# A change to a kernel

A Trainium2 kernel in raw Bass. Each change is traced through the code before it is run; then its result is given, and at the end why.

## The inputs

From the reference program:

~~~python
D_MODEL = 1024
BATCH = 1
SEQ = 256
DEPTH = 1
MEM_LEN = 256
D_MIX = D_MODEL
SSD_DIM = D_MIX // 2
SSD_HEAD_DIM = 64
SSD_HEADS = SSD_DIM // SSD_HEAD_DIM
SSD_GROUPS = 2
SSD_STATE = 64
CONV_K = 4
CHUNK = 128
SB_DIM = D_MIX - SSD_DIM
SB_HEAD_DIM = 64
SB_HEADS = SB_DIM // SB_HEAD_DIM
Q_BLOCK = 128
XA_HEADS = 4
XA_HEAD_DIM = 128
XA_DIM = XA_HEADS * XA_HEAD_DIM
D_FF = 4 * D_MODEL
EPS = 1e-5
GN = SSD_GROUPS * SSD_STATE
CONV_DIM = SSD_DIM + 2 * GN
IN_DIM = SSD_DIM + CONV_DIM + SSD_HEADS + 3 * SB_DIM
DEPTH_2 = 2
N_MIXERS = 2
N_CONV_LAYERS = (DEPTH_2 + N_MIXERS - 1) // N_MIXERS
N_NSA_LAYERS = DEPTH_2 // N_MIXERS
CONV_WIDTH = 31
N_HEADS = 16
HEAD_DIM = 64
N_KV = 4
GROUP = N_HEADS // N_KV
ROT_DIM = HEAD_DIM // 4
ROPE_THETA = 500000.0
CMP_LEN = 32
CMP_STRIDE = 16
CMP_HIDDEN = 256
SEL_LEN = 64
SEL_TOPK = 16
WINDOW = 512
D_FF_2 = 2816
FFN_CONV_WIDTH = 3
EPS_2 = 1e-6
PROJ_SIZES = (N_HEADS * HEAD_DIM,) + (N_KV * HEAD_DIM,) * 6 + (3 * N_HEADS,)
def setup_inputs(seed=0):
    out = dict(first_inputs(seed))
    for name, value in second_inputs(seed + 1).items():
        if name != "x":
            out[name + "_2"] = value
    return out
def setup_inputs(seed=0):
    import zlib
    import numpy as np
    out = dict(_drawn_inputs(seed))
    spreads = {}
    factors = {'conv_b': 3.416,
     'ssd_norm_g': 4.237,
     'sb_norm_g': 4.076,
     'norm_xa_g': 8.0,
     'norm_mem_g': 8.0,
     'norm_ff_g': 3.09,
     'conv_b_pw1_2': 3.88,
     'conv_ln_b_2': 4.075,
     'nsa_q_norm_2': 8.0,
     'nsa_kc_norm_2': 8.0,
     'nsa_ks_norm_2': 8.0,
     'nsa_kw_norm_2': 8.0,
     'nsa_pe_k_2': 8.0,
     'ffn_b_dw_2': 4.377}
    for name, (base, spread) in spreads.items():
        noise = np.random.default_rng([zlib.crc32(name.encode()), seed]).standard_normal(out[name].shape)
        drawn = base * np.exp(spread * noise) if base else spread * noise
        out[name] = __import__('jax').numpy.asarray(drawn.astype(out[name].dtype))
    for name, factor in factors.items():
        out[name] = (out[name] * factor).astype(out[name].dtype)
    return out
~~~

## The kernel

This version passes the check below. Parts that the changes do not touch are left out, as marked.

~~~python
from contextlib import ExitStack
import numpy as np
import concourse.bass as bass
from concourse import mybir
P = 128
T = 256
TT = T // P
D = 1024
KD = D // P
CH = 1024
RAW = 6
SPL = 4
# ... lines 13 to 19 left out
PE_TAPS = 12
N_CMP = (T - 32) // 16 + 1
EPS1, EPS2 = 1e-5, 1e-6
MASKED = -float(2 ** 100)
F32 = mybir.dt.float32
F32R = mybir.dt.float32r
ALU = mybir.AluOpType
ACT = mybir.ActivationFunctionType
AX = mybir.AxisListType.X
LAYERS = [("xbc", 6), ("q", 4), ("k", 4), ("z", 4), ("v", 4), ("mem_k", 4), ("mem_v", 4), ("w_out", 8),
          ("xq", 4), ("xo", 4), ("ff", 2 * FF_TILES), ("pw1", 16), ("pw2", 8), ("ffn0", 3 * UP_TILES),
          ("nsa_kc", 2), ("nsa_vc", 2), ("nsa_ks", 2), ("nsa_kw", 2), ("nsa_q", 2),
          ("ck_w1", 4), ("cv_w1", 4), ("nsa_q2", 6), ("nsa_v", 4), ("nsa_out", 8), ("ffn1", 3 * UP_TILES)]
START = {}
_n = 0
for _name, _count in LAYERS:
    START[_name] = _n
    _n += _count
N_CHUNKS = _n
VECTORS = [("mix_g", 8), ("conv_w", 24), ("conv_b", 6), ("d_skip", 4), ("ssd_g", 4), ("sb_g", 4), ("xa_g", 8),
           ("mem_g", 8), ("ff_g", 8), ("final_g", 8), ("mix2_g", 16), ("ffn2_g", 16), ("b_pw1", 16),
           ("w_dw", 8 * CONV_W), ("b_dw", 8), ("ln_g", 8), ("ln_b", 8), ("b_pw2", 8),
           ("q_g", 1), ("kc_g", 1), ("ks_g", 1), ("kw_g", 1), ("fconv", 2 * UP_TILES * 4),
           ("pe_k", 16), ("pe_v", 16), ("dt_bias", 8), ("a_log", 8)]
VCOL = {}
_n = 0
for _name, _count in VECTORS:
    VCOL[_name] = _n
    _n += _count
N_VEC = _n
CONSTS = [("ident", 128), ("neg_ones", 128), ("neg_upto", 128), ("tri", 128), ("strict", 128),
          ("block_ones", 128), ("rope", 128), ("neg_causal", 128), ("cmp_neg", 32), ("cmp_01", 32),
          ("v_mask", 128), ("cos", T), ("sin", T)]
CCOL = {}
_n = 0
for _name, _count in CONSTS:
    CCOL[_name] = _n
    _n += _count
N_CONST = _n
SMALLS = [("w_dt", 8 * 8), ("w_gate", 8 * 48), ("ck_w2", 2 * P), ("cv_w2", 2 * P)]
SCOL = {}
_n = 0
for _name, _count in SMALLS:
    SCOL[_name] = _n
    _n += _count
N_SMALL = _n
NORMS = ["mix", "mem", "ssd", "sb", "xa", "ff", "final", "mix2_0", "ln", "ffn2_0", "mix2_1", "ffn2_1"]
NORM = {n: i for i, n in enumerate(NORMS)}
NORM_DIM = {"ssd": 512, "sb": 512}
SQ_COUNT = {"ssd": 4, "sb": 4}
SQ_BASE = {}
_n = 0
for _name in NORMS:
    SQ_BASE[_name] = _n
    _n += SQ_COUNT.get(_name, 8)
PREPS = ["mix", "xa", "ff", "mix2_0", "ffn2_0", "mix2_1", "ffn2_1"]
PREP = {n: i for i, n in enumerate(PREPS)}
GAIN = {"mix": "mix_g", "xa": "xa_g", "ff": "ff_g", "mix2_0": "mix2_g", "mix2_1": "mix2_g",
        "ffn2_0": "ffn2_g", "ffn2_1": "ffn2_g"}
GY_BASE = {"mem": 0, "mixer": 8, "pw2": 16}
Y_BASE = {"mem": 0, "mixer": 8, "xa": 16, "pw2": 20, "nsa": 28}
SUMMED = ["mem", "xa", "ff", "ffn2_0", "ffn2_1"]
UPTO = 99
def program(nc, x_d, mem_d, stream_d, vec_d, const_d, small_d, out_d):
    stack = ExitStack()
    with stack:
        def sb(name, shape, dt=F32, where=stack):
            return where.enter_context(nc.sbuf_tensor(name, shape, dt))
        sems = {}
        def sem(name):
            if name not in sems:
                sems[name] = stack.enter_context(nc.semaphore(name))
            return sems[name]
        X = sb("X", [P, KD, T])
        G = sb("G", [P, KD, T])
        GY = sb("GY", [P, KD, T])
        SQ = sb("SQ", [P, KD, T])
        XH, XL = sb("XH", [P, KD, T], F32R), sb("XL", [P, KD, T], F32R)
        YH, YL = sb("YH", [P, KD, T], F32R), sb("YL", [P, KD, T], F32R)
        WR = sb("WR", [P, RAW, CH])
        WH, WL = sb("WH", [P, SPL, CH], F32R), sb("WL", [P, SPL, CH], F32R)
        VEC = sb("VEC", [P, N_VEC])
        CON = sb("CON", [P, N_CONST])
        SML = sb("SML", [P, N_SMALL])
        LNV = sb("LNV", [P, T])
        RS = sb("RS", [P, T])
        RS2 = sb("RS2", [P, T])
        SSUM = sb("SSUM", [P, T])
        ONES = sb("ONES", [P, P])
        EPS = sb("EPS", [P, 2])
        RST = sb("RST", [P, TT])
        def group(specs):
            inner = ExitStack()
            got = {n: sb(n, s, dt, inner) for n, s, dt in specs}
            inner.close()
            return got
        A = group([("XP", [P, 6, T + 4], F32), ("CV", [P, 6, T], F32), ("XB", [P, 6, T], F32),
                   ("ZT", [P, 4, T], F32), ("QT", [P, 4, T], F32), ("KT", [P, 2, 4, T], F32),
                   ("V", [P, TT, 512], F32), ("MEM", [P, KD, T], F32),
                   ("MK", [P, 4, T], F32), ("MV", [P, TT, 512], F32),
                   ("DTR", [P, TT, 8], F32), ("DT", [P, TT, 8], F32), ("DTE", [P, TT, 8], F32), ("AN", [P, TT, 8], F32),
                   ("EAL", [P, 8], F32), ("ABC", [P, TT, 8, P], F32), ("MM0", [P, 8, P], F32),
                   ("BT", [P, P], F32),
                   ("CBM", [P, 4, P], F32), ("ACL", [P, 3, 8], F32), ("DS", [P, 8], F32), ("DSX", [P, 12], F32)])
        XP, CV, XB, ZT, QT, KT, V, MEM = (A[n] for n in ("XP", "CV", "XB", "ZT", "QT", "KT", "V", "MEM"))
        MK, MV, DTR, DT, DTE, AN, EAL = (A[n] for n in ("MK", "MV", "DTR", "DT", "DTE", "AN", "EAL"))
        ABC, BT = (A[n] for n in ("ABC", "BT"))
        CE = SQ[:, 4:6, :].rearrange("p k (h l) -> p (k h) l", h=2)
        MM = (A["MM0"], ABC[:, 1])
        SEG = (CV[:, 0:4, :].rearrange("p k (h l) -> p (k h) l", h=2),
               XP.rearrange("p k t -> p (k t)")[:, 0:1024].rearrange("p (h l) -> p h l", h=8))
        EA = ABC[:, 0]
        XC = MEM[:, 4:8, :].rearrange("p k t -> p (k t)").rearrange("p (a n) -> p a n", a=2)
        XCD = CV[:, 4:6, :].rearrange("p k t -> p (k t)")
        CBM, ACL, DS, DSX = (A[n] for n in ("CBM", "ACL", "DS", "DSX"))
        ST = SQ[:, 7]
        SBE = MEM[:, 0:4, :].rearrange("p k t -> p (k t)").rearrange("p (a n) -> p a n", a=2)
        SBP = MEM[:, 4:8, :].rearrange("p k t -> p (k t)").rearrange("p (a n) -> p a n", a=2)
        SBW = CV[:, 0:4, :].rearrange("p k t -> p (k t)").rearrange("p (a n) -> p a n", a=2)
        OS = QT
        B = group([("SG", [P, 2, T], F32), ("AT", [P, 2, T], F32), ("UP", [P, KD, T + CONV_W - 1], F32),
                   ("CX", [P, KD, T], F32), ("CB", [P, 2, T], F32), ("MU", [P, T], F32),
                   ("DG", [P, 2, PE_TAPS, P], F32)])
# ... lines 143 to 164 left out
        gy_ready, yh_ready, yl_ready = sem("gy_ready"), sem("yh_ready"), sem("yl_ready")
        sq_ready, nps_ready, rstd_ready = sem("sq_ready"), sem("nps_ready"), sem("rstd_ready")
        dve_chain, act_chain, pool_chain = sem("dve_chain"), sem("act_chain"), sem("pool_chain")
        def vec(name, i=0):
            return VEC[:, VCOL[name] + i:VCOL[name] + i + 1]
# ... lines 170 to 174 left out
        last_chunk = min(N_CHUNKS, {1: START["w_out"] + 8, 2: START["ff"], 3: START["pw1"], 4: START["ffn0"],
# ... lines 176 to 178 left out
        for name, count in [("xbc", 6), ("q", 4), ("k", 4), ("z", 4), ("v", 2), ("mem_k", 4), ("mem_v", 2),
                            ("w_out", 8), ("xq", 4), ("xo", 8), ("ff", FF_TILES), ("pw1", 16), ("pw2", 8),
# ... lines 181 to 184 left out
        def ff_up(j):
            return START["ff"] + (0 if j == 0 else 2 * j - 1)
        def ff_down(j):
            return START["ff"] + (2 * j + 2 if j < FF_TILES - 1 else 2 * FF_TILES - 1)
# ... lines 189 to 253 left out
        SC, PC = (GY[:, i:i + 2, :].rearrange("p k (a n) -> p (k a) n", n=16) for i in (0, 2))
        HREP = GY[:, 4:6, :].rearrange("p s (h m) -> p s h m", h=2)
        OT = GY[:, 6:8, :].rearrange("p s (t f) -> p s t f", t=2)
        HE = GY[:, 6:8, :]
# ... lines 258 to 422 left out
        def act_nsa(act, ch, sp, rstd):
# ... lines 424 to 434 left out
            act.preload_act_table_set("natural_log_exp_and_others")
            sp.to(START["nsa_kc"] + 1 + AHEAD)
            rstd("mix2_1", RS)
# ... lines 438 to 498 left out
        def dve_nsa(dve, ch, sp, used, scaled, rstd_done):
            link = ch.link
            link(dve.tensor_scalar(GQ8[:, 0:1], vec("q_g"), 0.125, None, ALU.mult))
            link(dve.tensor_copy(IDR[:, :], con("ident")))
            dve.tensor_copy(NCR[:, :], con("neg_causal")).then_inc(sem("consts_rounded"), 1)
            rstd_done("mix2_1")
# ... lines 505 to 508 left out
            def normed(n):
                dve.wait_ge(sem("hrs_done"), n + 1)
                x = KN[:, n % 2] if n < 4 else QN[:, n - 4]
                g = vec("ks_g") if n < 2 else vec("kw_g") if n < 4 else GQ8[:, 0:1]
# ... lines 513 to 616 left out
            for s_ in range(2):
                for e in range(2):
                    h, g = slice(64 * e, 64 * e + 64), 2 * s_ + e
                    dve.scalar_tensor_tensor(KB[h, s_, 16 * e:16 * e + N_CMP], KC[h, 15 * g:15 * g + 15], vec("kc_g")[h],
# ... lines 621 to 705 left out
        def _(sp):
# ... lines 707 to 711 left out
            for c in range(1, RAW):
                sp.dma_start(WR[:, c], stream_d[c]).then_inc(raw_loaded[c], 16)
                if c == 2:
                    sp.dma_start(MEM[:], mem_d).then_inc(sem("mem_loaded"), 16)
# ... lines 716 to 734 left out
        def _(pe):
# ... lines 736 to 749 left out
                                skip_group_check=True)
                if k == n - 1:
                    ins.then_inc(nps_ready, 1)
            def sum_squares(name):
                for k in range(SQ_COUNT.get(name, 8)):
                    sum_square(name, k)
            def summed_squares(name):
                pe.wait_ge(sem("ssum_ready"), SUMMED.index(name) + 1)
                pe.matmul(mis[:, 0, 0:T], ONES[:, :], SSUM[:, :], start=True, stop=True,
                          skip_group_check=True).then_inc(nps_ready, 1)
            def rstd_columns(out, name):
                pe.wait_ge(rstd_ready, NORM[name] + 1)
                for tt in range(TT):
                    ins = pe.matmul(out[:, tt:tt + 1], RS[:, tt * P:tt * P + P], con("ident", 0, 1), start=True, stop=True,
                                    skip_group_check=True)
                ins.then_inc(sem("rst_ps"), 1)
            def tile(c, t, hi, lo, base=None, slot=None, bank=None, first=False, norm=None):
                slot = c % SPL if slot is None else slot
                bank = t % 2 if bank is None else bank
                chunk_ready(c)
                if not first:
                    acc_ready(t)
                for k in range(KD):
                    if base is not None:
                        pe.wait_ge(base[0], base[1] + k + 1)
                    ins = three(acc[:, bank, 0:T], slot, k * P, hi[:, k], lo[:, k], k == 0, k == KD - 1)
                    if k == KD - 1:
                        ins.then_inc(w_used, 1)
                    if norm is not None:
                        sum_square(norm, k)
            def token_part(c0, t0, hi, lo, i, halves=range(2)):
                if i == 0 and 0 in halves:
                    acc_ready(t0)
                    acc_ready(t0 + 1)
                c = c0 + i
                if 0 in halves:
                    chunk_ready(c)
                for k in halves:
                    kk = 2 * i + k
                    wh, wl = (w[:, c % SPL, k * 512:k * 512 + 512] for w in (WH, WL))
                    for tt in range(TT):
                        o = acc[:, (t0 + tt) % 2, :]
                        xh, xl = (x[:, kk, tt * P:tt * P + P] for x in (hi, lo))
                        pe.matmul(o, xh, wh, start=kk == 0, stop=False, skip_group_check=True)
                        pe.matmul(o, xh, wl, start=False, stop=False, skip_group_check=True)
                        ins = pe.matmul(o, xl, wh, start=False, stop=kk == KD - 1, skip_group_check=True)
                if 1 in halves:
                    ins.then_inc(w_used, 1)
            def token_major(c0, t0, hi, lo, halfway=None):
                for i in range(4):
                    token_part(c0, t0, hi, lo, i)
                    if i == 1 and halfway is not None:
                        halfway()
            xl0 = (xl_ready, 8 * PREP["mix"])
            pe.wait_ge(sem("ones_done"), 3)
            for j in range(6):
                c = START["xbc"] + j
                tile(c, j, XH, XL, base=xl0 if j == 0 else None, first=j < 2, norm="mix" if j == 0 else None)
# ... lines 808 to 818 stand in the diff
                for k in range(KD):
                    ins = pe.matmul(mis[:, 1, tt * 8:tt * 8 + 8], G[:, k, tt * P:tt * P + P],
                                    small("w_dt")[:, k * 8:k * 8 + 8], start=k == 0, stop=k == KD - 1,
                                    skip_group_check=True)
            ins.then_inc(sem("dt_ps"), 1)
            def mem_key(j):
                tile(START["mem_k"] + j, TILE["mem_k"] + j, YH, YL, base=(yl_ready, Y_BASE["mem"]) if j == 0 else None)
            pe.wait_ge(sem("xb_done"), 6)
            for c in range(TT):
                for j in range(4):
                    ins = pe.transpose(big[:, c, j * P:j * P + P], XB[:, j, c * P:c * P + P], con("ident"))
                ins.then_inc(sem("xs_ps"), 1)
            for c in range(TT):
                for g in range(2):
                    h = slice(64 * g, 64 * g + 64)
                    ins = pe.matmul(big[:, 2 + g, c * P:c * P + P], XB[h, 4, c * P:c * P + P],
                                    XB[h, 5, c * P:c * P + P], start=True, stop=True, skip_group_check=True)
            ins.then_inc(sem("cb_ps"), 1)
            pe.transpose(big[:, 3, 256:384], XB[:, 4, 0:P], con("ident")).then_inc(sem("bt_ps"), 1)
            mem_key(0)
            mem_key(1)
            pe.wait_ge(sem("an_done"), 1)
            for c in range(TT):
                pe.matmul(mis[:, 1, 32 + 8 * c:40 + 8 * c], con("tri"), AN[:, c, :], start=True, stop=True,
                          skip_group_check=True)
            pe.matmul(mis[:, 1, 48:56], ONES[:, :], AN[:, 0, :], start=True, stop=True,
                      skip_group_check=True).then_inc(sem("acl_ps"), 1)
            pe.wait_ge(sem("abc_done"), 1)
            pe.wait_ge(sem("xs_read"), 1)
            for c in range(TT):
                for h in range(8):
                    ins = pe.matmul(big[:, 2 * c + h // 4, (h % 4) * P:(h % 4 + 1) * P], ABC[:, c, h, :], con("tri"),
                                    start=True, stop=True, skip_group_check=True)
                ins.then_inc(sem("seg_ps"), 1)
            mem_key(2)
            pe.wait_ge(sem("xcd_done"), 1)
            for g in range(2):
                ins = pe.matmul(mis[64 * g:64 * g + 64, 0, 0:256], BT[:, 64 * g:64 * g + 64],
                                XCD[:, 256 * g:256 * g + 256], start=True, stop=True, skip_group_check=True)
            ins.then_inc(sem("st_ps"), 1)
            mem_key(3)
            def scores(h):
                p = h // 2
                if h >= 2:
                    pe.wait_ge(sem("sb_arg"), h - 1)
                z, k = big[:, h % 2, :], KT[:, h % 2, p, :]
                pe.matmul(z[:, 0:T], k[:, 0:P], QT[:, p, :], start=True, stop=True, skip_group_check=True)
                pe.matmul(z[:, T:T + P], k[:, P:T], QT[:, p, P:T], start=False, stop=True,
                          skip_group_check=True).then_inc(sem("sb_z"), 1)
            pe.wait_ge(sem("seg_done"), 16)
            scores(0)
            for c in range(TT):
                pe.wait_ge(sem("mm_done"), c + 1)
                if c == 1:
                    pe.wait_ge(sem("ce_done"), 1)
                for h in range(8):
                    p, g = h // 2, h // 4
                    half = slice(64 * (h % 2), 64 * (h % 2) + 64)
# ... lines 877 to 900 left out
            for i in range(SB_HEADS + 2):
# ... lines 902 to 911 left out
                if i == 3:
                    sum_squares("ssd")
            sum_squares("sb")
# ... lines 915 to 935 left out
            def xa_out(h):
                pe.wait_ge(sem("xa_pt"), h + 1)
                if h >= 2:
                    pe.wait_ge(yl_ready, Y_BASE["xa"] + h - 1)
# ... lines 940 to 943 left out
            for i in range(XA_HEADS + 3):
                if i < XA_HEADS:
                    tile(START["xq"] + i, TILE["xq"] + i, XH, XL, base=(xl_ready, 8 * PREP["xa"]) if i == 0 else None)
                if i == 0:
                    summed_squares("xa")
# ... lines 949 to 954 left out
            for i in range(4):
                c = START["xo"] + i
                chunk_ready(c)
                for m in range(2):
                    t = TILE["xo"] + 2 * i + m
                    acc_ready(t)
                    for k in range(4):
                        if i == 0 and m == 0:
                            pe.wait_ge(yl_ready, Y_BASE["xa"] + k + 1)
# ... lines 964 to 974 left out
            C0, T0 = START["ff"], TILE["ff"]
            tile(C0, T0, XH, XL, base=(xl_ready, 8 * PREP["ff"]))
            summed_squares("ff")
# ... lines 978 to 994 left out
            sum_squares("final")
# ... lines 996 to 1022 left out
            sum_squares("ln")
# ... lines 1024 to 1027 left out
            def ffn(i):
                C0, T0 = START[f"ffn{i}"], TILE[f"ffn{i}"]
                base_u = FF_TILES + i * UP_TILES
                tile(C0, T0, XH, XL, base=(xl_ready, 8 * PREP[f"ffn2_{i}"]))
                summed_squares(f"ffn2_{i}")
                tile(C0 + 1, T0 + 1, XH, XL)
                def step(c, tl, uc, cs, ts, us, first):
                    tile(c, tl, XH, XL, slot=cs % SPL, bank=ts % 2)
                    tile(c + 1, tl + 1, XH, XL, slot=(cs + 1) % SPL, bank=(ts + 1) % 2)
                    pe.wait_ge(u_low, uc)
                    wide(c + 2, (cs + 2) % SPL, us % 2, first, False)
                for t, js in turns_of_up(pe):
                    cs, ts, us = C0 + 3 * js - 1, T0 + 2 * js, base_u + js
                    step(plus(t, 12, cs), plus(t, 8, ts), plus(t, 4, us), cs, ts, js - 1, js == 1)
                pe.wait_ge(u_low, base_u + UP_TILES)
                c = C0 + 3 * UP_TILES - 1
                wide(c, c % SPL, (UP_TILES - 1) % 2, False, True)
            ffn(0)
            if UPTO <= 5:
                return
            pe_nsa(pe, tile, token_major, three, rstd_columns, chunk_ready, acc_ready)
            for j in range(KD):
                tile(START["nsa_out"] + j, TILE["nsa_out"] + j, YH, YL, base=(yl_ready, Y_BASE["nsa"]) if j == 0 else None)
            if UPTO <= 6:
                return
            ffn(1)
        @block.scalar
        def _(act):
            ch = Chain(act, act_chain)
            link = ch.link
            def high(turn, per, cs):
                act.wait_ge(raw_loaded[cs % RAW], plus(turn, 16 * per // RAW, 16 * (cs // RAW + 1)))
                if cs >= SPL:
                    act.wait_ge(w_used, plus(turn, per, cs - SPL + 1))
                act.activation(WH[:, cs % SPL], WR[:, cs % RAW], ACT.Copy).then_inc(w_high, 1)
            sp = Splitter(high)
            def prep_one(name, k):
                act.wait_ge(gx_ready, 8 * PREP[name] + k + 1)
                act.activation(XH[:, k], G[:, k], ACT.Copy).then_inc(xh_ready, 1)
                act.activation(SQ[:, k], X[:, k], ACT.Square).then_inc(sq_ready, 1)
            def prep(name):
                for k in range(KD):
                    prep_one(name, k)
            def rstd(name, out):
                act.wait_ge(nps_ready, NORM[name] + 1)
                e = EPS[:, int(NORM[name] > NORM["final"]):int(NORM[name] > NORM["final"]) + 1]
                link(act.activation(LNV[:, :], mis[:, 0, 0:T], ACT.Ln, bias=e, scale=1.0 / NORM_DIM.get(name, D)))
                act.activation(out[:, :], LNV[:, :], ACT.Exp, scale=-0.5).then_inc(rstd_ready, 1)
            def y_high(stage, k):
                act.wait_ge(gy_ready, GY_BASE[stage] + k + 1)
                act.activation(YH[:, k], GY[:, k], ACT.Copy).then_inc(yh_ready, 1)
            act.preload_act_table_set("natural_log_exp_and_others")
            sp.to(1)
            prep("mix")
            sp.to(3)
            act.wait_ge(sem("ones_done"), 3)
            rstd("mix", RS)
            link(act.activation(EAL[:, :], VEC[:, VCOL["a_log"]:VCOL["a_log"] + 8], ACT.Exp))
            sp.to(4)
            act.wait_ge(sem("mem_loaded"), 16)
# ... lines 1088 to 1098 stand in the diff
            act.wait_ge(acc_free, TILE["z"] + 4)
            act.activation(ZT[:, :, :], ZT[:, :, :], ACT.Silu).then_inc(sem("z_silu"), 1)
            sp.to(START["mem_k"] + AHEAD)
            act.preload_act_table_set("natural_log_exp_and_others")
            act.wait_ge(sem("dtr_done"), 1)
            link(act.activation(DTE[:, :, :], DTE[:, :, :], ACT.Exp))
            act.activation(DTE[:, :, :], DTE[:, :, :], ACT.Ln, bias=1.0).then_inc(sem("dte_done"), 1)
            sp.to(START["mem_k"] + 2 + AHEAD)
            act.wait_ge(sem("ds_in"), 1)
            act.activation(DS[:, :], DS[:, :], ACT.Exp).then_inc(sem("ds_done"), 1)
            act.wait_ge(sem("seg_ps"), 2)
            act.activation(EA[:, :, :], big[:, 2:4, :].rearrange("p a (h l) -> p (a h) l", h=4),
                           ACT.Exp).then_inc(sem("ea_done"), 1)
            for c in range(TT):
                act.wait_ge(sem("seg_done"), 8 * c + 8)
                act.activation(SEG[c], SEG[c], ACT.Exp).then_inc(sem("seg_exp"), 1)
                sp.to(START["mem_k"] + 3 + c + AHEAD)
            def sb_soft(h):
                act.wait_ge(sem("sb_z"), h + 1)
                e = SBE[:, h % 2, 0:384]
                link(act.activation(e, big[:, h % 2, 0:384], ACT.Abs))
                link(act.activation(e, e, ACT.Exp, scale=-1.0))
                act.activation(e, e, ACT.Ln, bias=1.0).then_inc(sem("sb_ln"), 1)
            def sb_exp(h):
                act.wait_ge(sem("sb_arg"), h + 1)
                w = SBW[:, h % 2, 0:384]
                act.activation(w, w, ACT.Exp).then_inc(sem("sb_we"), 1)
            for i in range(SB_HEADS + 1):
                sp.to(START["mem_v"] + min(i // 2, 3) + 1 + AHEAD)
                if i < SB_HEADS:
                    sb_soft(i)
                if i >= 1:
                    sb_exp(i - 1)
                if i == 1:
                    for p in range(4):
                        act.wait_ge(sem("ys_done"), p + 1)
                        act.activation(SQ[:, p], YS(p), ACT.Square).then_inc(sq_ready, 1)
                if i == 4:
                    rstd("ssd", RS2)
            for k in range(4):
                y_high("mixer", k)
            for p in range(4):
                act.wait_ge(sem("os_done"), p + 1)
                act.activation(SQ[:, p], OS[:, p], ACT.Square).then_inc(sq_ready, 1)
            rstd("sb", RS2)
            for k in range(4, 8):
                y_high("mixer", k)
            for j in range(KD):
                sp.to(START["w_out"] + j + 1 + AHEAD)
                prep_one("xa", j)
            if UPTO <= 1:
                return
            sp.to(START["xq"] + 1 + AHEAD)
            rstd("xa", RS)
            def xa_exp(h):
                act.wait_ge(sem("xa_nm"), h + 1)
                for tt in range(TT):
                    ch.add(act.activation(SEG_P(h)[:, tt, :], big[:, h % 2, tt * T:tt * T + T], ACT.Exp,
# ... lines 1157 to 1173 left out
            for i in range(4):
                sp.to(START["xo"] + i + 1 + AHEAD)
                prep_one("ff", 2 * i)
                prep_one("ff", 2 * i + 1)
# ... lines 1178 to 1183 left out
            C0 = START["ff"]
            sp.to(C0 + 1 + AHEAD)
            rstd("ff", RS)
# ... lines 1187 to 1205 left out
            rstd("final", RS2)
# ... lines 1207 to 1211 left out
            rstd("mix2_0", RS)
            for j in range(8):
                sp.to(C0 + 2 * j + 1 + AHEAD)
                act.wait_ge(acc_free, TILE["pw1"] + 2 * j + 1)
                act.activation(SG[:, j % 2], SG[:, j % 2], ACT.Sigmoid,
                               bias=vec("b_pw1", 2 * j)).then_inc(sem("gate_done"), 1)
                sp.to(C0 + 2 * j + 2 + AHEAD)
            act.preload_act_table_set("natural_log_exp_and_others")
# ... lines 1220 to 1222 left out
            rstd("ln", RS2)
            for k in range(KD):
                act.wait_ge(gy_ready, GY_BASE["pw2"] + k + 1)
                silu = ch.add(act.activation(GY[:, k], GY[:, k], ACT.Silu, bias=vec("ln_b", k), scale=vec("ln_g", k)))
                if k >= 1:
                    act.wait_ge(act_chain, silu - 1)
                    act.activation(YH[:, k - 1], GY[:, k - 1], ACT.Copy).then_inc(yh_ready, 1)
            act.wait_ge(act_chain, silu)
            act.activation(YH[:, KD - 1], GY[:, KD - 1], ACT.Copy).then_inc(yh_ready, 1)
            for j in range(KD):
                sp.to(START["pw2"] + j + 1 + AHEAD)
                prep_one("ffn2_0", j)
            if UPTO <= 4:
                return
            def ffn(i):
# ... lines 1238 to 1243 left out
                act.preload_act_table_set("natural_log_exp_and_others")
                rstd(f"ffn2_{i}", RS)
# ... lines 1246 to 1268 left out
            act_nsa(act, ch, sp, rstd)
            for j in range(KD):
                sp.to(START["nsa_out"] + j + 1 + AHEAD)
                prep_one("ffn2_1", j)
# ... lines 1273 to 1276 left out
        def _(dve):
            ch = Chain(dve, dve_chain)
            link = ch.link
            def low(turn, per, cs):
                dve.wait_ge(w_high, plus(turn, per, cs + 1))
                dve.tensor_tensor(WL[:, cs % SPL, 0:LO_DVE], WR[:, cs % RAW, 0:LO_DVE],
                                  WH[:, cs % SPL, 0:LO_DVE].bitcast(F32), ALU.subtract).then_inc(w_low_dve, 1)
            sp = Splitter(low)
            def gx(name, k):
                i = int(name[-1]) if name[-2] == "_" else 0
                dve.tensor_scalar(G[:, k], X[:, k], vec(GAIN[name], 8 * i + k), None,
                                  ALU.mult).then_inc(gx_ready, 1)
            def used(c, turn=0, per=0):
                dve.wait_ge(w_used, plus(turn, per, c + 1))
            def scaled(out, ts, turn=0, per=0, wait=True):
                dve.tensor_tensor(out, acc[:, ts % 2, 0:T], RS[:, :], ALU.mult).then_inc(acc_free, 1)
                if wait:
                    dve.wait_ge(acc_free, plus(turn, per, ts + 1))
            def add_square(name, k, before=[0]):
                if k == 0:
                    return
                dve.wait_ge(sq_ready, SQ_BASE[name] + k + 1)
                if k > 1:
                    dve.wait_ge(dve_chain, before[0])
                ins = dve.tensor_tensor(SSUM[:, :], SQ[:, 0] if k == 1 else SSUM[:, :], SQ[:, k], ALU.add)
                if k < KD - 1:
                    before[0] = ch.add(ins)
                else:
                    ins.then_inc(sem("ssum_ready"), 1)
            def residual(ts, k, name):
                link(dve.tensor_tensor(X[:, k], acc[:, ts % 2, 0:T], X[:, k], ALU.add))
                dve.sem_inc(acc_free, 1)
                gx(name, k)
                if k > 0:
                    add_square(name, k - 1)
                if k == KD - 1:
                    add_square(name, k)
            def rstd_done(name):
                dve.wait_ge(rstd_ready, NORM[name] + 1)
            dve.memset(XP[:, :, 0:3], 0.0)
            for e in range(2):
                dve.memset(KT[64 * (1 - e):64 * (1 - e) + 64, e], 0.0)
            dve.wait_ge(sem("vec_loaded"), 16)
            for k in range(KD):
                if k % 2 == 0:
                    dve.wait_ge(sem(f"x_loaded{k // 2}"), 16)
                gx("mix", k)
            sp.to(2)
            rstd_done("mix")
            def conv_in(j):
                x = lambda i: XP[:, j, i:i + T]
                w = lambda i: vec("conv_w", 4 * j + i)
                link(dve.tensor_scalar(CV[:, j], x(0), w(0), vec("conv_b", j), ALU.mult, ALU.add))
                for i in range(1, 4):
                    ins = dve.scalar_tensor_tensor(CV[:, j], x(i), w(i), CV[:, j], ALU.mult, ALU.add)
                    if i < 3:
                        link(ins)
                ins.then_inc(sem("cv_done"), 1)
            for j in range(6):
                sp.to(j + 1 + AHEAD)
# ... lines 1337 to 1356 stand in the diff
                for e in range(2):
# ... lines 1358 to 1363 stand in the diff
                sp.to(START["z"] + j + 1 + AHEAD)
                used(START["z"] + j)
                scaled(ZT[:, j], TILE["z"] + j, wait=False)
            for i in range(4):
                sp.to(START["v"] + i + 1 + AHEAD)
            used(START["v"] + 3)
            for tt in range(TT):
                dve.tensor_scalar(V[:, tt], acc[:, (TILE["v"] + tt) % 2, :], RST[:, tt:tt + 1], None,
                                  ALU.mult).then_inc(acc_free, 1)
            dve.wait_ge(sem("dt_ps"), 1)
            for tt in range(TT):
                ins = dve.scalar_tensor_tensor(DTR[:, tt], mis[:, 1, tt * 8:tt * 8 + 8], RST[:, tt:tt + 1],
                                               VEC[:, VCOL["dt_bias"]:VCOL["dt_bias"] + 8], ALU.mult, ALU.add)
                link(ins)
            dve.scalar_tensor_tensor(DTE[:, :, :], DTR[:, :, :], -1.0, DTR[:, :, :], ALU.mult,
                                     ALU.min).then_inc(sem("dtr_done"), 1)
            sp.to(START["mem_k"] + AHEAD)
            dve.wait_ge(sem("dte_done"), 1)
            link(dve.scalar_tensor_tensor(DT[:, :, :], DTR[:, :, :], 0.0, DTE[:, :, :], ALU.max, ALU.add))
            link(dve.scalar_tensor_tensor(AN[:, :, :], DT[:, :, :], -1.0,
                                          EAL[:, :].unsqueeze(1).broadcast_to([P, TT, 8]), ALU.mult, ALU.mult))
            dve.sem_inc(sem("an_done"), 1)
            dve.tensor_copy(ABC.rearrange("p c h l -> p (c h) l"),
                            AN.rearrange("p c h -> p (c h)").unsqueeze(2).broadcast_to([P, 16, P])).then_inc(
                sem("abc_done"), 1)
            def mem_key(j):
                sp.to(START["mem_k"] + j + 1 + AHEAD)
                used(START["mem_k"] + j)
                dve.tensor_copy(MK[:, j], acc[:, (TILE["mem_k"] + j) % 2, 0:T]).then_inc(acc_free, 1)
            dve.wait_ge(sem("const_loaded"), 16)
            for c in range(TT):
                dve.wait_ge(sem("xs_ps"), c + 1)
                link(dve.tensor_tensor(XC[:, c].rearrange("p (h d) -> p h d", h=8),
                                       big[:, c, :].rearrange("p (h d) -> p h d", h=8),
                                       DT[:, c, :].unsqueeze(2).broadcast_to([P, 8, 64]), ALU.mult))
            dve.wait_ge(sem("bt_ps"), 1)
            dve.tensor_copy(BT[:, :], big[:, 3, 256:384])
            dve.wait_ge(sem("cb_ps"), 1)
            dve.tensor_tensor(CBM.rearrange("p (c g) s -> p g c s", c=2),
                              big[:, 2:4, 0:T].rearrange("p g (c s) -> p g c s", c=2),
                              con("tri").unsqueeze(1).unsqueeze(1).broadcast_to([P, 2, 2, P]),
                              ALU.mult).then_inc(sem("xs_read"), 1)
            dve.wait_ge(sem("acl_ps"), 1)
            link(dve.tensor_copy(ACL[:, :, :], mis[:, 1, 32:56].rearrange("p (c h) -> p c h", c=3)))
            dve.tensor_tensor(DS[:, :], ACL[:, 2, :], ACL[:, 0, :], ALU.subtract).then_inc(sem("ds_in"), 1)
            mem_key(0)
            mem_key(1)
            dve.wait_ge(sem("ds_done"), 1)
            dve.tensor_tensor(XCD[:, :].rearrange("p (h d) -> p h d", h=8), XC[:, 0].rearrange("p (h d) -> p h d", h=8),
                              DS[:, :].unsqueeze(2).broadcast_to([P, 8, 64]), ALU.mult).then_inc(sem("xcd_done"), 1)
            for c in range(TT):
                dve.wait_ge(sem("seg_ps"), c + 1)
                if c == 1:
                    dve.wait_ge(sem("ea_done"), 1)
                for h in range(8):
                    dve.tensor_scalar(SEG[c][:, h, :], big[:, 2 * c + h // 4, (h % 4) * P:(h % 4 + 1) * P],
                                      ACL[:, c, h:h + 1], 0.0, ALU.subtract, ALU.min).then_inc(sem("seg_done"), 1)
            for c in range(TT):
# ... lines 1422 to 1435 left out
            for p in range(4):
                link(dve.scalar_tensor_tensor(XP[:, p, 0:T], XB[:, p], vec("d_skip", p),
# ... lines 1438 to 1457 left out
            for i in range(SB_HEADS + 1):
# ... lines 1459 to 1474 left out
                if i == 5:
                    rstd_done("ssd")
                    for k in range(4):
                        dve.scalar_tensor_tensor(GY[:, k], YS(k), vec("ssd_g", k), RS2[:, :], ALU.mult,
                                                 ALU.mult).then_inc(gy_ready, 1)
            out_tile(3)
            rstd_done("sb")
            for k in range(4):
                dve.scalar_tensor_tensor(GY[:, 4 + k], OS[:, k], vec("sb_g", k), RS2[:, :], ALU.mult,
                                         ALU.mult).then_inc(gy_ready, 1)
            for j in range(KD):
                sp.to(START["w_out"] + j + 1 + AHEAD)
                used(START["w_out"] + j)
                residual(TILE["w_out"] + j, j, "xa")
# ... lines 1489 to 1491 left out
            for i in range(XA_HEADS + 3):
# ... lines 1493 to 1498 left out
                if i < XA_HEADS:
                    sp.to(START["xq"] + i + 1 + AHEAD)
                    used(START["xq"] + i)
                    if i == 0:
                        rstd_done("xa")
# ... lines 1504 to 1510 left out
                if i >= 3:
                    h = i - 3
                    dve.wait_ge(yh_ready, Y_BASE["xa"] + h + 1)
                    dve.tensor_tensor(YL[:, h], XO(h), YH[:, h].bitcast(F32),
                                      ALU.subtract).then_inc(yl_ready, 1)
            for i in range(4):
                dve.wait_ge(sem("xo_half"), i + 1)
                residual(TILE["xo"] + 2 * i, 2 * i, "ff")
                sp.to(START["xo"] + i + 1 + AHEAD)
                used(START["xo"] + i)
                residual(TILE["xo"] + 2 * i + 1, 2 * i + 1, "ff")
# ... lines 1522 to 1525 left out
            def hidden(turn, per, js):
                ts = TILE["ff"] + js
# ... lines 1528 to 1532 left out
            C0 = START["ff"]
            sp.to(C0 + 1 + AHEAD)
            rstd_done("ff")
# ... lines 1536 to 1564 left out
            rstd_done("final")
            for k in range(KD):
                link(dve.scalar_tensor_tensor(X[:, k], X[:, k], vec("final_g", k), RS2[:, :], ALU.mult, ALU.mult))
# ... lines 1568 to 1573 left out
            rstd_done("mix2_0")
# ... lines 1575 to 1582 left out
            def gated(j):
                dve.wait_ge(acc_free, TILE["pw1"] + 2 * j + 2)
                dve.wait_ge(sem("gate_done"), j + 1)
                dve.scalar_tensor_tensor(UPAD[:, j, CONV_W - 1:], AT[:, j % 2], vec("b_pw1", 2 * j + 1), SG[:, j % 2],
# ... lines 1587 to 1590 left out
            for j in range(KD + 1):
                even, odd = (CX[:, j], CB[:, j % 2]) if j < KD else (None, None)
                for n in range(CONV_W - PE_TAPS):
                    i = PE_TAPS + n
                    if j < KD:
                        x, w, o = UPAD[:, j, i:i + T], vec("w_dw", CONV_W * j + i), (even, odd)[n % 2]
                        if n == 0:
                            dve.wait_ge(sem("up_ready"), j + 1)
                            before = ch.add(dve.tensor_scalar(o, x, w, vec("b_dw", j), ALU.mult, ALU.add))
                        elif n == 1:
                            last = ch.add(dve.tensor_scalar(o, x, w, None, ALU.mult))
                        else:
                            dve.wait_ge(dve_chain, before)
                            before, last = last, ch.add(dve.scalar_tensor_tensor(o, x, w, o, ALU.mult, ALU.add))
# ... lines 1605 to 1624 left out
            rstd_done("ln")
            for k in range(KD):
                dve.tensor_tensor(GY[:, k], CX[:, k], RS2[:, :], ALU.mult).then_inc(gy_ready, 1)
            for j in range(KD):
# ... lines 1629 to 1631 left out
                link(dve.scalar_tensor_tensor(X[:, j], acc[:, t % 2, 0:T], vec("b_pw2", j), X[:, j], ALU.add, ALU.add))
                dve.sem_inc(acc_free, 1)
                gx("ffn2_0", j)
                if j > 0:
                    add_square("ffn2_0", j - 1)
            add_square("ffn2_0", KD - 1)
# ... lines 1638 to 1640 left out
            def ffn(i):
# ... lines 1642 to 1673 left out
                rstd_done(f"ffn2_{i}")
# ... lines 1675 to 1686 left out
            dve_nsa(dve, ch, sp, used, scaled, rstd_done)
            for j in range(KD):
                sp.to(START["nsa_out"] + j + 1 + AHEAD)
                used(START["nsa_out"] + j)
                residual(TILE["nsa_out"] + j, j, "ffn2_1")
# ... lines 1692 to 1697 left out
        def _(pool):
# ... lines 1699 to 1706 left out
            def y_low(stage, k):
                pool.wait_ge(yh_ready, Y_BASE[stage] + k + 1)
                pool.tensor_tensor(YL[:, k], GY[:, k], YH[:, k].bitcast(F32), ALU.subtract).then_inc(yl_ready, 1)
# ... lines 1710 to 1720 left out
            for k in range(KD):
                sp.to(11 + AHEAD + k)
                y_low("mem", k)
# ... lines 1724 to 1726 left out
            for j in range(KD):
                sp.to(START["w_out"] + j + 1 + AHEAD)
                x_low("xa", j)
# ... lines 1730 to 1732 left out
            for i in range(4):
                sp.to(START["xo"] + i + 1 + AHEAD)
                x_low("ff", 2 * i)
                x_low("ff", 2 * i + 1)
            if UPTO <= 2:
                return
            C0 = START["ff"]
# ... lines 1740 to 1769 left out
            for j in range(KD):
                sp.to(START["pw2"] + j + 1 + AHEAD)
                x_low("ffn2_0", j)
# ... lines 1773 to 1799 left out
            for j in range(KD):
                sp.to(START["nsa_out"] + j + 1 + AHEAD)
                x_low("ffn2_1", j)
# ... lines 1803 to 1842 left out
def kernel(**inputs):
# ... lines 1844 to 1853 left out
    def ff(w1, w2):
# ... lines 1855 to 1869 left out
    stream = [_outer(xbc, 6), _outer(q, 4), _outer(k, 4), _outer(z, 4), _token(v), _outer(a["w_xk"][0], 4),
              _token(a["w_xv"][0]), _outer(a["w_out"][0], 8), _outer(a["w_xq"][0], 4),
              _outer(a["w_xo"][0], 8).reshape(4, 2, P, 512).transpose(0, 2, 1, 3).reshape(4, P, CH),
              ff(a["w_ff1"][0], a["w_ff2"][0]), _outer(pw1[:, gate_then_a], 16), _outer(a["conv_w_pw2_2"][0], 8),
# ... lines 1874 to 1885 left out
    columns = {
# ... lines 1887 to 1889 left out
        "mem_g": _features(a["norm_mem_g"][0], 8), "ff_g": _features(a["norm_ff_g"][0], 8),
# ... lines 1891 to 1909 left out
    arrays = {"x_t": feature_major(a["x"]), "mem_t": feature_major(a["mem"]), "weights": stream, "vectors": vectors,
# ... lines 1911 to 1919 left out
~~~

## The check

Each version is built for the chip and then run in the instruction-level simulator with its race detector on. The run must end, and the outputs must be finite and agree with the reference within bounds. A version can fail by a data race, a semaphore race, a deadlock, NaN or inf, wrong values, a read of memory that it has not written, or a refusal by the build. The simulator fills memory that was never written with NaN and refuses most reads of bytes that still belong to an earlier tile.

## Change 1, to the kernel above

~~~diff
--- before.py
+++ after.py
@@ -808,11 +808,11 @@
                 if j == 3:
                     pe.wait_ge(sem("const_loaded"), 16)
                     rstd_columns(mis[:, 1, 16:18], "mix")
-                if j == 4:
-                    summed_squares("mem")
             for name in ("q", "k", "z"):
                 for j in range(4):
                     tile(START[name] + j, TILE[name] + j, XH, XL)
+                    if (name, j) == ("k", 0):
+                        summed_squares("mem")
             token_major(START["v"], TILE["v"], XH, XL)
             pe.wait_ge(sem("small_loaded"), 16)
             for tt in range(TT):
@@ -1088,11 +1088,12 @@
             for k in range(KD):
                 act.activation(SQ[:, k], MEM[:, k], ACT.Square).then_inc(sq_ready, 1)
             sp.to(4 + AHEAD)
-            rstd("mem", RS2)
             for j in range(6):
                 act.wait_ge(sem("cv_done"), j + 1)
                 act.activation(XB[:, j], CV[:, j], ACT.Silu).then_inc(sem("xb_done"), 1)
                 sp.to(5 + AHEAD + j)
+            act.preload_act_table_set("natural_log_exp_and_others")
+            rstd("mem", RS2)
             for k in range(8):
                 sp.to(11 + AHEAD + k)
                 y_high("mem", k)
@@ -1337,20 +1338,14 @@
                 used(START["xbc"] + j)
                 scaled(XP[:, j, 3:3 + T], TILE["xbc"] + j)
                 conv_in(j)
-                if j == 3:
-                    for k in range(KD):
-                        add_square("mem", k)
             for j in range(4):
                 sp.to(START["q"] + j + 1 + AHEAD)
                 used(START["q"] + j)
                 t = TILE["q"] + j
                 dve.scalar_tensor_tensor(QT[:, j], acc[:, t % 2, 0:T], 0.125, RS[:, :], ALU.mult,
                                          ALU.mult).then_inc(acc_free, 1)
-            rstd_done("mem")
-            dve.wait_ge(sem("mem_loaded"), 16)
             for k in range(KD):
-                dve.scalar_tensor_tensor(GY[:, k], MEM[:, k], vec("mem_g", k), RS2[:, :], ALU.mult,
-                                         ALU.mult).then_inc(gy_ready, 1)
+                add_square("mem", k)
             for j in range(4):
                 sp.to(START["k"] + j + 1 + AHEAD)
                 used(START["k"] + j)
@@ -1358,6 +1353,12 @@
                     h = slice(64 * e, 64 * e + 64)
                     ins = dve.tensor_tensor(KT[h, e, j], acc[h, (TILE["k"] + j) % 2, 0:T], RS[h, :], ALU.mult)
                 ins.then_inc(acc_free, 1)
+                if j == 1:
+                    rstd_done("mem")
+                    dve.wait_ge(sem("mem_loaded"), 16)
+                    for k in range(KD):
+                        dve.scalar_tensor_tensor(GY[:, k], MEM[:, k], vec("mem_g", k), RS2[:, :], ALU.mult,
+                                                 ALU.mult).then_inc(gy_ready, 1)
             dve.wait_ge(sem("rst_ps"), 1)
             link(dve.tensor_copy(RST[:, :], mis[:, 1, 16:18]))
             for j in range(4):
~~~

### Trace

1. The diff, hunk by hunk.
 - PE: `summed_squares("mem")` leaves the xbc loop at `j == 4` and now follows `tile` for ("k", 0). It touches `ssum_ready`, `nps_ready`, SSUM and `mis[:, 0, 0:T]`.
 - ACT: `rstd("mem", RS2)` moves from before the six Silu steps to after them, behind a new `preload_act_table_set`. It touches `nps_ready`, LNV, RS2 and `rstd_ready`.
 - DVE: the eight `add_square("mem", k)` calls leave xbc `j == 3` and now follow the q loop. They touch SQ, SSUM, `sq_ready` and `ssum_ready`.
 - DVE: `rstd_done("mem")`, the `mem_loaded` wait and the eight GY writes with `gy_ready` move from before the k loop to inside it, at the end of `j == 1`.

2. Constants. LAYERS gives START xbc = 0, q = 6, k = 10, z = 14, v = 18. SPL is 4 and RAW is 6. AHEAD stands in an omitted line, so it stays symbolic as A. The Splitter body is omitted too. The calls with `to(j + 1 + A)` before `used(j)`, and `to(1)` before the first tile, show that `to(n)` takes chunks up to n - 1. ACT and DVE use the same class with the same kind of argument.

3. First place: PE at the moved sum. It waits `ssum_ready >= SUMMED.index("mem") + 1` = 1. DVE gives this at `add_square("mem", 7)`, after q `j = 3`. That q step needs `used(9)`, so `w_used >= 10`, which PE produces at q tile 3, before k tile 0. Its split is `to(6 + 3 + 1 + A)` = `to(10 + A)`. ACT's Silu loop ends with `to(5 + A + 5)` = `to(10 + A)`, ahead of `rstd("mem")`. The q steps therefore lack nothing from the moved rstd. PE's k tile 0 is chunk 10 and needs eleven chunks split. With A of at least 1, `to(10 + A)` covers them on ACT and DVE. Pool's early split lines are omitted, but they are unchanged. This place closes on those counts.

4. Order of the norm sum. `nps_ready` counts mix = 1, then mem = 2. `NORM["mem"] + 1` is 2, and PE still issues mem second. Does the new write to `mis[:, 0]` overtake ACT's Ln read for mix? PE's mem sum follows `ssum_ready`. That increment follows DVE's `rstd_done("mix")`, and the mix Exp behind it waits for the Ln by `link`. The read is finished.

5. SQ and SSUM. `add_square` waits `sq_ready >= SQ_BASE["mem"] + k + 1`, with `SQ_BASE["mem"]` = 8, so 10 for k = 1 and 16 for k = 7. ACT makes the mem squares after EAL and before `sp.to(4 + A)`. The next SQ writer in ACT's printed order is the ssd Square, far later. SSUM's partial sums wait on `dve_chain` from k = 2 on. Operands and widths are those of the removed lines.

6. ACT's table. After Silu, the new preload names the set that the Trainium skill's ScalarE page describes as holding both exp and ln, so Ln and Exp have their functions. The old place ran these before Silu. The ZT Silu later is unchanged code and is followed by its own preload.

7. DVE k loop, `j = 0`. It calls `sp.to(10 + 0 + 1 + A)` = `to(11 + A)`. Its newest `low` is for chunk cs = 10 + A and runs `dve.wait_ge(w_high, plus(turn, per, cs + 1))`, so `w_high >= 11 + A`. ACT reaches that chunk only after `rstd("mem")`, at `sp.to(11 + AHEAD + k)` with k = 0. The rstd needs PE's sum after k tile 0, which steps 3 and 4 supply. ACT then makes high for chunk 10 + A. `w_high` becomes 11 + A and DVE finishes `j = 0`.

8. ACT's next instruction. Still at k = 0 of that loop comes `y_high("mem", 0)`, which is `act.wait_ge(gy_ready, GY_BASE["mem"] + 0 + 1)`, so `gy_ready >= 1`. Who gives the first `gy_ready`? The first printed increments in DVE's program are the eight mem GY writes. They now stand under `if j == 1:`, after that trip's split, `used` and KT writes.

9. DVE k loop, `j = 1`. The trip begins with `sp.to(10 + 1 + 1 + A)` = `to(12 + A)`. Its `low` for chunk 11 + A waits `w_high >= 12 + A`. The only printed increment of `w_high` is ACT's `high`. ACT calls it for chunk 11 + A in `sp.to(11 + AHEAD + 1)`, at k = 1 of its loop, which lies behind `y_high("mem", 0)`.

10. Does anything break the circle? ACT stands at `gy_ready >= 1` with the counter at 0. DVE stands at `w_high >= 12 + A` with the counter at 11 + A. Each wait is in its engine's own program, and the Trainium skill's PSUM page calls the ScalarE and VectorE queues strict FIFO, so neither engine reaches past its wait. A cancels: both sides speak of chunk 11 + A whatever A is. If `to` counted one chunk differently, it would do so on both engines. The `last_chunk` cap is far above this index. The only route from DVE to ACT's missing value is the block that DVE cannot reach.

11. Comparison with the removed placing. There the GY writes followed q `j = 3`, whose split ended at `to(10 + A)`, a count ACT had met before any `y_high("mem", ...)`. The two-trip shift asks for 12 + A, while ACT offers 11 + A before needing GY. The mismatch is therefore real, not a misreading of a constant.

12. Remaining places. RS2 has no other user between the mem norm and ssd, and XC's overwrite of MEM[:, 4:8] follows the GY reads in DVE's program. PE can finish at most the chunks split by all parties, then waits too. Step 3's doubt about PE's position is harmless.

13. Weighing. No race or bad value was found ahead of the stall. The circle between ACT's `gy_ready` wait and DVE's `w_high` wait holds on every schedule and comes early, in the k projection. The forecast is that the run stops there in a deadlock.

Verdict before the run: it deadlocks (chance of passing: 3 in 100).

### Result

The version deadlocked.

~~~text
DeadlockException: Deadlock detected!
simulate(): machine quiescent with 56 timeline(s) still parked — deadlock:
  core 0 I-10900: parked on SemWait { wait: SyncWait { sync_type: semaphore, id: 115, ant_name: Some("yh_ready"), wait_mode: sem_ge_imm, wait_value: Some(1), wait_reg: None }, receive_overhead_ns: 35 }
  core 0 I-539: parked on SemWait { wait: SyncWait { sync_type: semaphore, id: 110, ant_name: Some("acc_free"), wait_mode: sem_ge_imm, wait_value: Some(12), wait_reg: None }, receive_overhead_ns: 29 }
[cut]
~~~

## Trying a fix

Steps 8 to 10 found this circle. `yh_ready` at 1 is the wait of `y_low("mem", 0)`, starved by ACT's `gy_ready` wait; `acc_free` at 12 is the increment of DVE's stalled `j = 1`, likely awaited by PE. Other parked lines are cut.

~~~diff
--- before.py
+++ after.py
@@ -1354,5 +1354,5 @@
                     ins = dve.tensor_tensor(KT[h, e, j], acc[h, (TILE["k"] + j) % 2, 0:T], RS[h, :], ALU.mult)
                 ins.then_inc(acc_free, 1)
-                if j == 1:
+                if j == 0:
                     rstd_done("mem")
                     dve.wait_ge(sem("mem_loaded"), 16)
~~~

At `j = 0` DVE asks only for `to(11 + AHEAD)`, which ACT finishes before `y_high("mem", 0)`. The eight GY writes then precede `to(12 + AHEAD)`. The rstd needs only k tile 0 and the sum behind it, with chunk 10 inside the earlier splits. The count of increments is unchanged. A hidden fault in left-out Pool or `acc_ready` lines is the remaining risk, and a small one. Chance of passing: 90 in 100.

The patched version passed the check.

The run confirms that moving the block one trip earlier ends the stall, and its race detector found nothing in the moved sum, rstd or GY writes; the version was not run on a chip. The patch cures the fault and keeps the change, giving up only the placing behind trip 1, so that trip's KT writes now wait behind the norm. Coverage of chunk 10 by Pool's splits was a reading of left-out lines.

## Why change 1 failed

ACT's `gy_ready` wait in `y_high("mem", 0)` stands ahead of its split of chunk 11 + AHEAD, and DVE's first GY write stood behind its own wait for that split. Both waits sit in program order, and the Trainium skill's PSUM page calls the ScalarE and VectorE queues strict FIFO. The parked lines printed show only two waits starved by this circle; the circle itself is read from the code, and the patched run bears it out. Before the change the GY writes stood ahead of the k loop, where DVE had asked only for 10 + AHEAD, a count that ACT met before its first `gy_ready` wait. A chip would hang too (not run).

The trace in hindsight. The forecast was right, by the real cause. Steps 7 to 10 decided it, and they hold.

Steps 2, 3 and 7 rested on the left-out Splitter body and AHEAD. Both runs fit their reading: trip 1 did not give its count in the first, and the patched version passes with the writes behind trip 0, the last trip whose split ACT can serve before it waits for GY. Its pass also bears out step 3's placing of the sum and the moved `rstd("mem", RS2)`. By step 7 the first run had already passed the moved sum and rstd of step 4 and the adds of step 5 when it stalled; it stopped before the GY writes and the later users of SQ, RS2 and MEM in steps 5 and 12. The patched version ran past all these places with no race reported.

To carry over. When a producer block moves behind a wait of its own engine on another engine, compare the count which that wait demands with the count the other engine reaches before it first waits for the moved block. Here the wait was a later trip's chunk split.
